# A change to a kernel

A Trainium2 kernel in raw Bass. Each change is traced through the code before it is run; then its result is given, and at the end why.

## The inputs

From the reference program:

~~~python
D_MODEL = 1024
BATCH = 1
SEQ = 256
DEPTH = 1
CHUNK = 64
MIX_W = D_MODEL
POOL_W = MIX_W // 2
CONV_W = MIX_W - POOL_W
POOL_WINDOWS = (2, 4, 8, 16)
N_POOL_GROUPS = len(POOL_WINDOWS)
POOL_GROUP_W = POOL_W // N_POOL_GROUPS
N_CONV_GROUPS = 4
CONV_K = 3
IN_PROJ_W = POOL_W + 3 * CONV_W
MEM_LEN = 256
N_XHEADS = 4
XHEAD_DIM = D_MODEL // N_XHEADS
N_EXPERTS = 32
TOP_K = 4
D_FF = D_MODEL
SWIGLU_LIMIT = 7.0
SWIGLU_ALPHA = 1.702
EXPERT_BLOCK = 256
RMS_EPS = 1e-5
kernel_name = "hybrid_pool_conv_xattn_moe_encoder"
_drawn_inputs = setup_inputs
def setup_inputs(seed: int = 0) -> dict:
    key = jax.random.key(seed)
    ks = jax.random.split(key, 24)
    f32 = jnp.float32
    nrm = lambda k, shape, scale: jax.random.normal(k, shape, f32) * scale
    gain = lambda k, shape: 1.0 + 0.05 * jax.random.normal(k, shape, f32)
    L = DEPTH
    return {
        "x": jax.random.normal(ks[0], (BATCH, SEQ, D_MODEL), f32),
        "mem": jax.random.normal(ks[1], (BATCH, MEM_LEN, D_MODEL), f32),
        "g_mix": gain(ks[2], (L, D_MODEL)),
        "w_in": nrm(ks[3], (L, D_MODEL, IN_PROJ_W), D_MODEL ** -0.5),
        "w_pool": nrm(ks[4], (L, N_POOL_GROUPS, POOL_GROUP_W, POOL_GROUP_W), POOL_GROUP_W ** -0.5),
        "pool_scale": 1.0 + 0.1 * jax.random.normal(ks[5], (L, POOL_W), f32),
        "conv_w": nrm(ks[6], (L, CONV_K, CONV_W), CONV_K ** -0.5),
        "w_out": nrm(ks[7], (L, MIX_W, D_MODEL), MIX_W ** -0.5),
        "g_xattn": gain(ks[8], (L, D_MODEL)),
        "g_mem": gain(ks[9], (L, D_MODEL)),
        "w_q": nrm(ks[10], (L, D_MODEL, D_MODEL), D_MODEL ** -0.5),
        "w_k": nrm(ks[11], (L, D_MODEL, D_MODEL), D_MODEL ** -0.5),
        "w_v": nrm(ks[12], (L, D_MODEL, D_MODEL), D_MODEL ** -0.5),
        "w_o": nrm(ks[13], (L, D_MODEL, D_MODEL), D_MODEL ** -0.5),
        "g_moe": gain(ks[14], (L, D_MODEL)),
        "w_router": nrm(ks[15], (L, D_MODEL, N_EXPERTS), D_MODEL ** -0.5),
        "b_router": nrm(ks[16], (L, N_EXPERTS), 0.01),
        "w_gate_up": nrm(ks[17], (L, N_EXPERTS, D_MODEL, 2 * D_FF), D_MODEL ** -0.5),
        "b_gate_up": nrm(ks[18], (L, N_EXPERTS, 2 * D_FF), 0.01),
        "w_down": nrm(ks[19], (L, N_EXPERTS, D_FF, D_MODEL), D_FF ** -0.5),
        "b_down": nrm(ks[20], (L, N_EXPERTS, D_MODEL), 0.01),
        "g_final": gain(ks[21], (D_MODEL,)),
    }
def setup_inputs(seed=0):
    import zlib
    import numpy as np
    out = dict(_drawn_inputs(seed))
    spreads = {}
    factors = {'g_xattn': 3.219,
     'g_mem': 4.112,
     'b_gate_up': 35.745,
     'b_down': 40.721,
     'g_moe': 2.812,
     'b_router': 7.214}
    for name, (base, spread) in spreads.items():
        noise = np.random.default_rng([zlib.crc32(name.encode()), seed]).standard_normal(out[name].shape)
        drawn = base * np.exp(spread * noise) if base else spread * noise
        out[name] = __import__('jax').numpy.asarray(drawn.astype(out[name].dtype))
    for name, factor in factors.items():
        out[name] = (out[name] * factor).astype(out[name].dtype)
    return out
~~~

## The kernel

This version passes the check below. Parts that the changes do not touch are left out, as marked.

~~~python
from contextlib import ExitStack
import numpy as np
import concourse.bass as bass
from concourse import mybir
F32 = mybir.dt.float32
F32R = mybir.dt.float32r
I32 = mybir.dt.int32
BF16 = mybir.dt.bfloat16
ALU = mybir.AluOpType
ACT = mybir.ActivationFunctionType
AX = mybir.AxisListType
P = 128
D = 1024
KC = D // P
SEQ = 256
TC = SEQ // P
HALF = 512
# ... lines 18 to 23 left out
E = 32
PARTS = 3
TOP_K = 4
CAP = 64
# ... lines 28 to 31 left out
FAR = 1e30
KB = 256
FRONT_RING = 8
CHUNK = 2048
# ... lines 36 to 42 left out
UNIT_SLOTS = (2, 3, 0, 1, 4, 5, 6, 7, 9, 10, 8)
RING = len(UNIT_SLOTS)
PAIRED_FROM, PAIRED_TO = 4 * RING, TOTAL - PER_EXPERT
PAIRS = RING // 2
def ring_plan():
    last, count, transfers, slot_of, full = {}, [0] * RING, [], [], []
    n = pair = 0
    while n < TOTAL:
        if n < PAIRED_FROM:
            into = [UNIT_SLOTS[n % RING]]
        else:
            into = list(UNIT_SLOTS[2 * (pair % PAIRS):2 * (pair % PAIRS) + 2])
            pair += 1
        wide = PAIRED_FROM <= n < PAIRED_TO and (True or n % PER_EXPERT < GATE_UP)
        for group in ([into] if wide else [[i] for i in into]):
# ... lines 58 to 60 left out
            for i in group:
                last[i] = n
                slot_of.append(i)
                full.append((group[0], count[group[0]]))
                n += 1
    return transfers, slot_of, full, count
TRANSFERS, SLOT_OF, FULL, SLOT_COUNT = ring_plan()
HI_BUFS, LO_BUFS = 4, 4
R_ORDER = {"w_v": (0, 1, 2, 3), "w_out": (0, 1, 2, 3), "w_o": (0, 2, 1, 3)}
ROW_MIX, ROW_XATTN, ROW_MOE, ROW_POOL, ROW_CONV, ROW_MEM = 0, 8, 16, 24, 28, 40
N_ROWS = 40
A_BANK = dict(u0=0, u1=1, C0=2, v0=3, d0=0, C1=4, v1=5, pool0=1, d1=0, B0=2, pool1=3, B1=0, k0=1, k1=0, k2=2, k3=3,
# ... lines 73 to 80 stand in the diff
def t_use(name):
    b = [name in uses for uses in T_USES].index(True)
    return b, T_USES[b].index(name) + 1
def program(nc, x, mem, g_mix, w_in, w_pool, pool_scale, conv_w, w_out, g_xattn, g_mem, w_q, w_k,
            w_v, w_o, g_moe, w_router, b_router, w_gate_up, b_gate_up, w_down, b_down, g_final, out):
    with ExitStack() as ctx:
        def sb(name, shape, dt=F32):
            return ctx.enter_context(nc.sbuf_tensor(name, shape, dt))
        def sem(name):
            return ctx.enter_context(nc.semaphore(name))
        base = (nc.sbuf_base + 63) // 64 * 64
        sb("arena", [P, 214 * KB])
# ... lines 93 to 116 left out
        h_rows, n_rows = at("h_rows", 144, [P, TC, D]), at("n_rows", 152, [P, TC, D])
        acc, out_rows = n_rows, h_rows
        c_buf = at("c_buf", 152, [P, 2, SEQ])
        bias_part = [at(f"bias_part{i}", 154 + 1.5 * i, [P, 3 * D // 4], BF16) for i in range(PARTS)]
        w_hi = [at(f"w_hi{i}", 160 + 4 * i, [P, CHUNK // 2], F32R) for i in range(HI_BUFS)]
        w_lo = [at(f"w_lo{i}", 176 + 4 * i, [P, CHUNK // 2], F32R) for i in range(LO_BUFS)]
        xg_sb = y_sb = at("xg_sb", 160, [P, HALF])
        xT = [at(f"xT{i}", 162 + 2 * i, [P, HALF]) for i in range(2)]
        g_sb = at("g_sb", 166, [P, SEQ])
        glu = act = at("glu", 167, [P, HALF])
        lin = at("lin", 169, [P, HALF])
        sig = actT = at("sig", 171, [P, HALF])
        sel = at("sel", 173, [P, TC, CAP])
        selg = [at(f"selg{i}", 173.5 + i, [P, TC, 2, CAP]) for i in range(2)]
        onehot = [at(f"onehot{i}", 175.5 + 0.125 * i, [PARTS * E, CAP], BF16) for i in range(2)]
        bias = at("bias", 208, [PARTS * E, 3 * D], BF16)
# ... lines 133 to 138 stand in the diff
        slot_no = sb("slot_no", [P, CAP])
        frame_no = sb("frame_no", [P, PAD])
        vec_rows = sb("vec_rows", [N_ROWS, P])
        mem_gain_rows = sb("mem_gain_rows", [KC, P])
        vec = sb("vec", [P, N_ROWS + KC])
        gain_moe = sb("gain_moe", [P, KC])
        wr_sb = sb("wr_sb", [P, KC, E])
        br_sb = sb("br_sb", [P, E])
        stat = sb("stat", [P, 5, 4, TC])
        eps = sb("eps", [P, 1])
        warm = sb("warm", [P, 1])
        smax = sb("smax", [P, 4, HEADS, TC])
        qscale = sb("qscale", [P, 2, TC])
# ... lines 152 to 158 stand in the diff
        place = sb("place", [P, TC, E + 1])
        cnt_i = sb("cnt_i", [1, E], I32)
        most_f = sb("most_f", [1, 1])
# ... lines 162 to 168 stand in the diff
        gain_in = sem("gain_in")
        x_in = [sem("x_in0"), sem("x_in1")]
        mem_in = [sem("mem_in0"), sem("mem_in1")]
        mem_gain_in, first_half_in, sel_rstd_ok = sem("mem_gain_in"), sem("first_half_in"), sem("sel_rstd_ok")
        vec_in, wp_in, wr_in, br_in, raw_in, bias_in, gfin_in = (
            sem(n) for n in ("vec_in", "wp_in", "wr_in", "br_in", "raw_in", "bias_in", "gfin_in"))
        w_hi_ok, w_lo_ok = sem("w_hi_ok"), sem("w_lo_ok")
        halves_used = sem("halves_used")
        chunks_used = sem("chunks_used")
        mem_rstd_ok, diag_ok = sem("mem_rstd_ok"), sem("diag_ok")
        hi_ok = sem("hi_ok")
# ... lines 180 to 186 stand in the diff
        mixed = sem("mixed")
        z_used = sem("z_used")
        h_added = sem("h_added")
        neg_max, exps, probs_ok = sem("neg_max"), sem("exps"), sem("probs_ok")
        route_neg, route_exp, masked = sem("route_neg"), sem("route_exp"), sem("masked")
        wr_gained = sem("wr_gained")
        qscale_ok = sem("qscale_ok")
        warmed = sem("warmed")
        ranked, counted, routed = sem("ranked"), sem("counted"), sem("routed")
        link = sem("link")
# ... lines 197 to 202 stand in the diff
        sc_full, sc_added = sem("sc_full"), sem("sc_added")
        end_squares, end_link, stored = sem("end_squares"), sem("end_link"), sem("stored")
        end_root, end_out = sem("end_root"), sem("end_out")
        MIXED_FOR = (2, 2, 5, 5, 3, 3, 6, 6)
        block = ctx.enter_context(nc.Block())
        def columns(w, c):
            return w[0].rearrange("(k p) n -> p k n", p=P)[:, :, 256 * c:256 * (c + 1)]
        def rows(w, c):
            return w[0, 256 * c:256 * (c + 1), :].rearrange("(a p) n -> p a n", p=P)
# ... lines 212 to 217 left out
        first = {name: [n for n, _ in front].index(name) for name in ("w_in", "w_k", "w_out", "w_v", "w_q", "w_o")}
# ... lines 219 to 242 left out
        def row_complete(eng, use, i):
            if i < 3:
                eng.wait_ge(row_full, 3 * ("w_v", "w_out", "w_o").index(use) + i + 1)
            else:
                eng.wait_ge(halves_used, 2 * (first[use] + 4))
# ... lines 248 to 272 left out
        def _(sp):
# ... lines 274 to 277 left out
            for q, (_, src) in enumerate(front):
# ... lines 279 to 292 left out
                if q == first["w_q"]:
                    sp.wait_ge(bias_split, 2 * PARTS - 1)
                    for i in range(PARTS):
                        part = bias[E * i:E * (i + 1), :]
# ... lines 297 to 305 left out
            for slot in LOAD_ORDER[1:]:
# ... lines 307 to 320 left out
                elif slot == 6:
                    sp.wait_ge(lg_full, TC)
                load_unit(UNIT_SLOTS.index(slot))
            most = load_most(sp)
            for n, into, used_up in TRANSFERS:
                if n >= RING:
# ... lines 327 to 329 left out
                    else:
                        sp.dma_start(pair_slots[into[0]][:], expert_source(n // PER_EXPERT, n % PER_EXPERT, wide=2)) \
                            .then_inc(big_full[into[0]], 16)
# ... lines 333 to 339 left out
            for c in range(TC):
                for half in range(2):
                    part = slice(half * HALF, (half + 1) * HALF)
                    sp.wait_ge(end_out, 2 * c + half + 1)
                    sp.dma_start(out[0, P * c:P * (c + 1), part], out_rows[:, c, part]).then_inc(stored, 16)
            sp.wait_ge(stored, 16 * TC * 2)
        @block.gpsimd
        def _(pool):
            pool.memset(ident[:], 0.0).then_inc(cleared, 1)
            pool.memset(tri[:], 1.0).then_inc(cleared, 1)
            pool.wait_ge(cleared, 2)
            pool.affine_select(out=ident[:], in_=ident[:], compare_op=ALU.not_equal, fill=1.0, base=0,
                               pattern=[[-1, P]], channel_multiplier=1).then_inc(consts, 1)
            pool.affine_select(out=tri[:], in_=tri[:], compare_op=ALU.is_gt, fill=0.0, base=0,
                               pattern=[[1, P]], channel_multiplier=-1).then_inc(consts, 1)
            pool.memset(ones[:], 1.0).then_inc(consts, 1)
            pool.memset(eps[:], EPS).then_inc(consts, 1)
            pool.iota(frame_no[:], pattern=[[1, PAD]], base=1, channel_multiplier=0,
                      allow_small_or_imprecise_dtypes=True).then_inc(consts, 1)
            pool.memset(expert_id[:, E:E + 2], 0.0).then_inc(consts, 1)
            pool.wait_ge(consts, 6)
            for i in range(PARTS):
                pool.tensor_copy(expert_id[E * i:E * (i + 1), 0:E], ident[E * i:E * (i + 1), E * i:E * (i + 1)]).then_inc(consts, 1)
                pool.wait_ge(consts, 6 + i + 1)
            pool.memset(z_pad[:, :, 0:2], 0.0).then_inc(consts, 1)
            pool.iota(slot_no[:], pattern=[[1, CAP]], base=1, channel_multiplier=0,
                      allow_small_or_imprecise_dtypes=True).then_inc(consts, 1)
# ... lines 367 to 372 stand in the diff
                ins.then_inc(cleared, 1)
                pool.wait_ge(cleared, 2 + steps[0])
            for g, w in enumerate(WINDOWS):
                inside, later = band[:, g, 0:SEQ], band[:, g, SEQ:SEQ + P]
                step(pool.memset(later, 1.0 / w))
                step(pool.memset(band[:, g, PAD:SEQ], 1.0 / w))
                pool.wait_ge(counts_ok, g + 1)
                for part, n in ((later, P), (inside, SEQ)):
                    step(pool.affine_select(out=part, in_=part, compare_op=ALU.is_ge, fill=0.0, base=0,
                                            pattern=[[1, n]], channel_multiplier=-1))
                    step(pool.affine_select(out=part, in_=part, compare_op=ALU.is_ge, fill=0.0, base=w - 1,
                                            pattern=[[-1, n]], channel_multiplier=1))
                step(pool.tensor_tensor(later, later, ident[:], ALU.subtract))
                pool.tensor_tensor(inside[:, 0:P], inside[:, 0:P], ident[:], ALU.subtract).then_inc(banded, 1)
            b, n = t_use("x3")
            pool.wait_ge(t_full[b], n)
            pool.wait_ge(raw_in, 32)
            for i in range(PARTS):
                if i:
                    pool.tensor_tensor(bias_raw[:], bias_raw[:], bias_part[i - 1][:], ALU.subtract).then_inc(bias_split, 1)
# ... lines 393 to 399 stand in the diff
                b, n = t_use(name)
                if n > 1:
                    pe.wait_ge(t_free[b], n - 1)
                return ps[:, bank_t[b], :], t_full[b]
            def transpose_rows(name, src, pair):
                bank, done = t_begin(f"{name}{pair}")
                for c in range(2):
                    for t in range(TC):
                        k = 2 * pair + c
                        mm = pe.transpose(bank[:, c * SEQ + t * P:c * SEQ + (t + 1) * P],
                                          src[:, t, k * P:(k + 1) * P], ident[:])
                mm.then_inc(done, 1)
            def keep_clock(n):
                for _ in range(n):
                    pe.matmul(ps[:, bank_row[3], 0:P], ident[:], ident[:], start=True, stop=True)
# ... lines 415 to 424 left out
            def column_half(bank, j, src_hi, src_lo):
                hi, lo = (w[:].rearrange("p (k n) -> p k n", k=KC) for w in split_half(j))
                pe.wait_ge(w_hi_ok, j + 1)
                for n, (w, src) in enumerate(((hi, src_hi), (hi, src_lo), (lo, src_hi))):
                    if n == 2:
                        pe.wait_ge(w_lo_ok, j + 1)
                    for k in range(KC):
                        mm = pe.matmul(bank[:, (j % 2) * SEQ:(j % 2 + 1) * SEQ], w[:, k, :], src[:, k, :],
                                       start=(n == 0 and k == 0), stop=(n == 2 and k == KC - 1),
                                       skip_group_check=True)
                mm.then_inc(halves_used, 1)
# ... lines 436 to 439 left out
            def project_u(i):
                bank = a_begin(f"u{i}")
                for f in range(2):
# ... lines 443 to 445 left out
                    for n, (w, src) in enumerate(((hi, hn_hi), (hi, hn_lo), (lo, hn_hi))):
                        if n == 2:
                            pe.wait_ge(w_lo_ok, j + 1)
                        for k in range(4):
                            for t in range(TC):
                                mm = pe.matmul(bank[:, t * SEQ:(t + 1) * SEQ], src[:, 4 * f + k, t * P:(t + 1) * P], w[:, k, :],
                                               start=(f == 0 and n == 0 and k == 0 and t == 0), stop=(f == 1 and n == 2 and k == 3),
                                               skip_group_check=True)
                    mm.then_inc(halves_used, 1)
            def pool_frames(i):
# ... lines 456 to 458 left out
                for g in range(2):
                    cols = slice(g * P, (g + 1) * P)
                    pe.matmul(bank[:, g * SEQ:(g + 1) * SEQ], u_rows[:, i, 0, cols], band[:, 2 * i + g, 0:SEQ],
                              start=True, stop=False, skip_group_check=True)
                    mm = pe.matmul(bank[:, g * SEQ + P:(g + 1) * SEQ], u_rows[:, i, 1, cols], band[:, 2 * i + g, SEQ:SEQ + P],
# ... lines 464 to 551 left out
            def scores(h):
# ... lines 553 to 557 left out
                for t in range(TC):
                    for a in range(2):
                        mm = pe.matmul(bank[:, t * SEQ:(t + 1) * SEQ], qT[:, 2 * h + a, t * P:(t + 1) * P],
                                       kT[:, 2 * h + a, :], start=(a == 0), stop=(a == 1), skip_group_check=True)
                mm.then_inc(a_full, 1)
            def turn_probs(h):
                bank, done = t_begin(f"P{h}")
                pe.wait_ge(probs_ok, h + 1)
                for m in range(TC):
                    for t in range(TC):
                        mm = pe.transpose(bank[:, m * SEQ + t * P:m * SEQ + (t + 1) * P],
                                          probs[:, t, h, m * P:(m + 1) * P], ident[:])
                mm.then_inc(done, 1)
            def attend(h):
                bank = a_begin(f"o{h}")
                b, n = t_use(f"P{h}")
                pe.wait_ge(t_free[b], n)
                if h == 0:
                    pe.wait_ge(row_free, 4)
                for f in range(2):
                    for m in range(TC):
                        mm = pe.matmul(bank[:, f * SEQ:(f + 1) * SEQ],
                                       v_rows[:, m, (2 * h + f) * P:(2 * h + f + 1) * P], probsT[:, h, m, :],
                                       start=(m == 0), stop=(m == TC - 1), skip_group_check=True)
                mm.then_inc(a_full, 1)
# ... lines 583 to 595 left out
            def transpose_frames(g):
                bank, done = t_begin(f"g{g}")
                t, quad = g // 2, g % 2
                for i in range(4):
                    k = 4 * quad + i
                    mm = pe.transpose(bank[:, i * P:(i + 1) * P], h_rows[:, t, k * P:(k + 1) * P], ident[:])
                mm.then_inc(done, 1)
            def logits(g):
                b, n = t_use(f"g{g}")
                pe.wait_ge(t_free[b], n)
                t, quad = g // 2, g % 2
                for k in range(4 * quad, 4 * quad + 4):
                    mm = pe.matmul(ps[:, t, 0:E], gT[:, k, t * P:(t + 1) * P], wr_sb[:, k, :],
                                   start=(k == 0), stop=(k == KC - 1), skip_group_check=True)
                if quad == 1:
                    mm.then_inc(lg_full, 1)
            pe.wait_ge(h_added, 6)
# ... lines 613 to 630 stand in the diff
                for t in range(TC):
                    for half in range(2):
                        mm = pe.matmul(ps[CAP * half:CAP * (half + 1), bank_xg, :], sel_rstd[:, t, :],
# ... lines 634 to 655 stand in the diff
                        lhsT = xT[par][:, j * P + CAP * (c // 2):j * P + CAP * (c // 2 + 1)]
                        for bank in range(2):
                            for half in range(2):
                                cols = w[:, a * CHUNK + bank * D:a * CHUNK + (bank + 1) * D]
                                mm = pe.matmul(ps[CAP * half:CAP * (half + 1), bank, :], lhsT, columns_of(cols, half),
                                               start=False, stop=(c == GATE_UP - 1 and a == 1), skip_group_check=True)
                    mm.then_inc(chunks_used, 1)
                    if c == 0 and between is not None:
                        between()
            def turn_gates(s, par, ahead=1):
                pe.wait_ge(selg_ok, s + ahead)
                for t in range(TC):
                    mm = pe.transpose(ps[:, bank_t[1], t * P:(t + 1) * P],
                                      selg[par][:, t, :, :].rearrange("p d s -> p (d s)"), ident[:])
                mm.then_inc(gT_full, 1)
            def turn_act(s):
                pe.wait_ge(act_ok, s + 1)
                pe.wait_ge(g_ok, s + 1)
                for j in range(4):
                    mm = pe.transpose(ps[:, bank_t[1], j * P:(j + 1) * P], act[:].rearrange("s (p r) -> s r p", r=4)[:, j, :], ident[:])
                mm.then_inc(aT_full, 1)
            def bias_down(par):
                for half in range(2):
                    pe.matmul(ps[CAP * half:CAP * (half + 1), bank_y, :], onehot[par][:],
                              bias[:, 2 * D + half * HALF:2 * D + (half + 1) * HALF], start=True, stop=False,
                              skip_group_check=True)
            def down(s, wait_chunk):
                pe.wait_ge(aT_ok, s + 1)
                for h in range(DOWN):
                    w = wait_chunk(GATE_UP + h)
                    for r in range(4):
                        lhsT = actT[:, r * P + CAP * h:r * P + CAP * (h + 1)]
                        for half in range(2):
                            mm = pe.matmul(ps[CAP * half:CAP * (half + 1), bank_y, :], lhsT,
                                           w[:, r * D + half * HALF:r * D + (half + 1) * HALF], start=False,
                                           stop=(h == DOWN - 1 and r == 3), skip_group_check=True)
                    mm.then_inc(chunks_used, 1)
            def scatter(s):
                pe.wait_ge(y_ok, s + 1)
                for t in range(TC):
                    for half in range(2):
                        rws = slice(CAP * half, CAP * (half + 1))
# ... lines 698 to 715 stand in the diff
                turn_act(s)
                turn_tokens(s + 1)
                down(s, ring_chunk)
            scatter(E - 1)
            def again(b, e, k):
                s = k + E
                def ring_chunk(c):
                    pe.wait_ge(big_full[UNIT_SLOTS[c]], k * 16 + 16 * (SLOT_COUNT[UNIT_SLOTS[c]] + 1))
                    return slots[UNIT_SLOTS[c]][:]
                gather(s + 1)
                turn_tokens(s + 1)
                gate_up(s, 0, ring_chunk, ahead=2)
# ... lines 728 to 734 left out
        def _(act_e):
            def copy(dst, src, done):
                act_e.activation(dst, src, ACT.Copy).then_inc(done, 1)
            def fetch_table(fn):
                fetched[0] += 1
                act_e.activation(warm[:], ones[:, 0:1], fn).then_inc(warmed, 1)
                act_e.wait_ge(warmed, fetched[0])
            fetched = [0]
            def square(n, c, src, junk, done):
                act_e.activation(junk[:, c, :], src[:, c, :], ACT.Square, scale=D ** -0.5,
                                 accum_out=stat[:, n - 1, 0, c:c + 1]).then_inc(done, 1)
            def root_of(n):
                act_e.wait_ge(squares, TC * n)
                act_e.activation(stat[:, n - 1, 1, :], stat[:, n - 1, 0, :], ACT.Sqrt, bias=eps[:]).then_inc(root, 1)
            def t_out(name, fn):
                b, n = t_use(name)
                act_e.wait_ge(t_full[b], n)
                fn(ps[:, bank_t[b], :], t_free[b])
            def with_gain(dst, row, pair):
                def fn(bank, done):
                    for c in range(2):
                        k = 2 * pair + c
                        ins = act_e.activation(dst[:, k, :], bank[:, c * SEQ:(c + 1) * SEQ], ACT.Copy,
                                               scale=vec[:, row + k:row + k + 1])
                    ins.then_inc(done, 1)
                return fn
            def a_out(name, dst):
                bank, done = a_complete(act_e, name)
# ... lines 763 to 808 left out
            for i in range(4):
                r = row_complete(act_e, "w_v", i)
                act_e.activation(v_rows[:, r % 2, (r // 2) * HALF:(r // 2 + 1) * HALF], ps[:, bank_row[r], :], ACT.Copy,
                                 scale=stat[:, 1, 2, r % 2:r % 2 + 1]).then_inc(row_free, 1)
# ... lines 813 to 835 left out
            def softmax(h):
# ... lines 837 to 839 left out
                for t in range(TC):
                    ins = act_e.activation(probs[:, t, h, :], ps[:, A_BANK[f"s{h}"], t * SEQ:(t + 1) * SEQ], ACT.Exp,
# ... lines 842 to 849 left out
            def turned(h):
# ... lines 851 to 860 left out
            def frames_out(g):
                b, n = t_use(f"g{g}")
                act_e.wait_ge(t_full[b], n)
# ... lines 864 to 866 left out
            act_e.wait_ge(bias_in, 16 * 2 * PARTS)
# ... lines 868 to 875 left out
            for t in range(TC):
                act_e.activation(ex[:, t, :], lg[:, t, 0:E], ACT.Exp, bias=small[:, 0, t:t + 1]).then_inc(route_exp, 1)
            def tokens_out(s):
                act_e.wait_ge(xg_full, s + 1)
                copy(xg_sb[:], ps[:, bank_xg, :], xg_ok)
            def sigmoid(s):
                act_e.wait_ge(glu_ok, s + 1)
                act_e.activation(sig[:], glu[:], ACT.Sigmoid, scale=ALPHA).then_inc(sig_ok, 1)
            def gates_out(s):
                act_e.wait_ge(gT_full, s + 1)
                copy(g_sb[:], ps[:, bank_t[1], 0:SEQ], g_ok)
            def act_out(s):
                act_e.wait_ge(aT_full, s + 1)
                copy(actT[:], ps[:, bank_t[1], :], aT_ok)
            def y_out(s):
# ... lines 891 to 897 stand in the diff
                tokens_out(s + 1)
                gates_out(s)
                act_out(s)
                y_out(s)
            def again(b, e, k):
                s = k + E
                tokens_out(s + 1)
                sigmoid(s)
                gates_out(s)
# ... lines 907 to 910 left out
            for c in range(TC):
# ... lines 912 to 914 left out
                act_e.activation(stat[:, 4, 1, c:c + 1], stat[:, 4, 0, c:c + 1], ACT.Sqrt, bias=eps[:]).then_inc(end_root, 1)
        @block.vector
        def _(dve):
            links = [0]
            def linked(ins):
                links[0] += 1
                ins.then_inc(link, 1)
                dve.wait_ge(link, links[0])
# ... lines 923 to 933 left out
            def normalise(n, times):
                linked(dve.tensor_scalar(n_rows[:, 0, :], h_rows[:, 0, :], stat[:, n - 1, 2, 0:1], None, ALU.mult))
                dve.tensor_scalar(n_rows[:, 1, :], h_rows[:, 1, :], stat[:, n - 1, 2, 1:2], None, ALU.mult).then_inc(scaled, 1)
                dve.wait_ge(scaled, times)
            def t_with_gain(name, dst, row, pair):
                b, n = t_use(f"{name}{pair}")
                dve.wait_ge(t_full[b], n)
                gain = vec[:, row + 2 * pair:row + 2 * pair + 2].unsqueeze(2).broadcast_to([P, 2, SEQ])
# ... lines 942 to 944 left out
            def lo_tiles(name, pair, dst_hi, dst, row):
                b, _ = t_use(f"{name}{pair}")
                dve.wait_ge(hi_ok, HI_ORDER.index(f"{name}{pair}") + 1)
                for c in range(2):
                    k = 2 * pair + c
                    ins = dve.scalar_tensor_tensor(out=dst[:, k, :], in0=ps[:, bank_t[b], c * SEQ:(c + 1) * SEQ],
# ... lines 951 to 1055 left out
            def add_rows(use):
                for i in range(4):
                    r = row_complete(dve, use, i)
                    part = h_rows[:, r % 2, (r // 2) * HALF:(r // 2 + 1) * HALF]
# ... lines 1060 to 1071 left out
            dve.tensor_scalar(qscale[:, 0, :], stat[:, 2, 2, :], HEAD_DIM ** -0.5, None, ALU.mult).then_inc(qscale_ok, 1)
# ... lines 1073 to 1077 left out
            def largest(h):
                bank, _ = a_complete(dve, f"s{h}")
                linked(dve.tensor_reduce(smax[:, 0, h, :], bank.rearrange("p (c m) -> p c m", c=TC), AX.X, ALU.max))
                dve.tensor_tensor(smax[:, 1, h, :], smax[:, 0, h, :], qscale[:, 1, :], ALU.mult).then_inc(neg_max, 1)
            def scale_probs(h):
# ... lines 1083 to 1085 left out
                dve.tensor_scalar(probs[:, 1, h, :], probs[:, 1, h, :], smax[:, 3, h, 1:2], None, ALU.mult).then_inc(probs_ok, 1)
            def turned(h):
                b, n = t_use(f"P{h}")
                dve.wait_ge(t_full[b], n)
                dve.tensor_copy(probsT[:, h, :, :], ps[:, bank_t[b], :].rearrange("p (c t) -> p c t", c=TC)).then_inc(t_free[b], 1)
            def out_head(h):
                bank, done = a_complete(dve, f"o{h}")
                dve.wait_ge(hi_ok, HI_ORDER.index(f"o{h}") + 1)
                dve.tensor_tensor(hn_lo[:, 2 * h:2 * h + 2, :], bank.rearrange("p (a b) -> p a b", a=2),
                                  hn_hi[:, 2 * h:2 * h + 2, :].bitcast(F32), ALU.subtract).then_inc(done, 1)
# ... lines 1096 to 1103 left out
            gain = vec[:, ROW_MOE:ROW_MOE + KC].unsqueeze(2).broadcast_to([P, KC, E])
            dve.tensor_tensor(wr_sb[:], wr_sb[:], gain, ALU.mult).then_inc(wr_gained, 1)
            add_rows("w_o")
            def frames_out(g):
                b, n = t_use(f"g{g}")
                dve.wait_ge(t_full[b], n)
                t, quad = g // 2, g % 2
                dve.tensor_copy(gT[:, 4 * quad:4 * quad + 4, t * P:(t + 1) * P],
                                ps[:, bank_t[b], :].rearrange("p (k t) -> p k t", k=4)).then_inc(t_free[b], 1)
            frames_out(0), frames_out(2)
            find_rstd(4)
            def linked_pair(step):
                for t in range(TC):
# ... lines 1117 to 1130 stand in the diff
            def gates():
                dve.wait_ge(route_exp, TC)
                linked_pair(lambda t: dve.scalar_tensor_tensor(out=gate[:, t, 0:E], in0=ex[:, t, :], scalar=1.0,
                                                               in1=mask[:, t, :], op0=ALU.mult, op1=ALU.mult,
                                                               accum_out=small[:, 1, t:t + 1]))
                linked(dve.reciprocal(small[:, 2, :], small[:, 1, :]))
                linked_pair(lambda t: dve.tensor_scalar(gate[:, t, 0:E], gate[:, t, 0:E], small[:, 2, t:t + 1], None,
                                                        ALU.mult))
            def places():
                dve.wait_ge(ranked, 1)
                ranks = ps[:, 0, 0:TC * E].rearrange("p (c e) -> p c e", c=TC)
                linked(dve.scalar_tensor_tensor(out=place[:, :, 0:E], in0=ranks, scalar=1.0, in1=mask[:],
                                                op0=ALU.add, op1=ALU.mult))
            def counts():
                dve.wait_ge(counted, 1)
                number = ps[0:1, 1, 0:E]
# ... lines 1147 to 1153 stand in the diff
                    dve.scalar_tensor_tensor(out=sel[:], in0=at, scalar=float(shift), in1=slots, op0=ALU.subtract,
# ... lines 1155 to 1161 stand in the diff
                dve.tensor_tensor(sel_rstd[:], sel[:], rstd, ALU.mult).then_inc(sel_rstd_ok, 1)
            def weigh(s, e, par):
                for d in range(2):
                    ins = dve.tensor_tensor(selg[par][:, :, d, :], sel[:],
                                            gate[:, :, bass.ds(e, 1)].broadcast_to([P, TC, CAP]), ALU.mult)
                ins.then_inc(selg_ok, 1)
                dve.wait_ge(selg_ok, s + 1)
            def tokens_out(s, par):
                dve.wait_ge(xT_full, s + 1)
                gain = gain_moe[:].rearrange("p (h j) -> p j h", h=2).unsqueeze(3).broadcast_to([P, 4, 2, CAP])
                dve.tensor_tensor(xT[par][:].rearrange("p (j h s) -> p j h s", j=4, h=2),
                                  ps[:, bank_t[0], :].rearrange("p (j h s) -> p j h s", j=4, h=2), gain,
                                  ALU.mult).then_inc(xT_ok, 1)
            def activate(s):
                dve.wait_ge(chunks_used, s * PER_EXPERT + GATE_UP)
                dve.tensor_scalar(glu[:], ps[:, 0, :], LIMIT, None, ALU.min).then_inc(glu_ok, 1)
                dve.tensor_scalar(lin[:], ps[:, 1, :], LIMIT, -LIMIT, ALU.min, ALU.max).then_inc(step_link, 1)
                dve.wait_ge(glu_ok, s + 1)
                dve.wait_ge(step_link, s * 2 + 1)
                dve.scalar_tensor_tensor(out=lin[:], in0=lin[:], scalar=1.0, in1=glu[:], op0=ALU.add, op1=ALU.mult).then_inc(step_link, 1)
                dve.wait_ge(step_link, s * 2 + 2)
                dve.wait_ge(sig_ok, s + 1)
                dve.tensor_tensor(act[:], lin[:], sig[:], ALU.mult).then_inc(act_ok, 1)
            def add_back(s, before=acc):
                for t in range(TC):
                    b = 4 if t == 0 else 2
                    dve.wait_ge(sc_full, s * TC + t + 1)
# ... lines 1189 to 1202 stand in the diff
                normalise_selected(s + 1)
                weigh(s + 1, s + 1, par)
                activate(s)
                tokens_out(s + 1, par)
            prepare_and_activate(0, 1)
            add_back(0, before=h_rows)
            prepare_and_activate(1, 0)
            with dve.Fori(1, E // 2) as turn:
# ... lines 1211 to 1225 left out
            def end_linked(ins):
                ends[0] += 1
                ins.then_inc(end_link, 1)
# ... lines 1229 to 1231 left out
            for c in range(TC):
# ... lines 1233 to 1235 left out
                for half in range(2):
                    part = slice(half * HALF, (half + 1) * HALF)
                    dve.scalar_tensor_tensor(out=out_rows[:, c, part], in0=acc[:, c, part],
                                             scalar=stat[:, 4, 2, c:c + 1], in1=gfin[:, part], op0=ALU.mult,
                                             op1=ALU.mult).then_inc(end_out, 1)
# ... lines 1241 to 1255 left out
~~~

## The check

Each version is built for the chip and then run in the instruction-level simulator with its race detector on. The run must end, and the outputs must be finite and agree with the reference within bounds. A version can fail by a data race, a semaphore race, a deadlock, NaN or inf, wrong values, a read of memory that it has not written, or a refusal by the build. The simulator fills memory that was never written with NaN and refuses most reads of bytes that still belong to an earlier tile. The race detector takes semaphore waits and drains, with what follows from them, as order. Queue order serves between TensorE's matmuls and transposes, except in the row-tile case below; on another engine it does not order a compute instruction's write after an earlier compute instruction's read, whatever the distance. It also counts as data races, when nothing orders them, two engines on one PSUM bank and 32-partition quadrant, reads included; two matmuls from different row tiles of one tiling mode into one bank and quadrant; and two Pool instructions in which different Q7 cores both read or both write the same 16 partitions, the cores being counted from each operand's start partition. A wait on an engine's compute instruction covers its earlier compute instructions. Most reads of SBUF or PSUM bytes last written under another tensor's name are refused, padding included.

## Change 1, to the kernel above

~~~diff
--- before.py
+++ after.py
@@ -73,8 +73,8 @@
               q0=4, q1=5, s0=0, q2=1, s1=2, q3=3, s2=4, s3=5, o0=0, o1=1, o2=0, o3=1, logits=0)
 A_USES = list(A_BANK)
 FIRST_AFTER_ROWS = {"C0": 0, "v0": 1, "C1": 2, "v1": 3, "k2": 0, "k3": 1, "q0": 2, "q1": 3}
-T_USES = [["mem0", "x0", "x2", "scale", "h0", "h2", "P0", "P2", "g0", "g2"],
-          ["vecm", "mem1", "vec", "x1", "x3", "h1", "h3", "P1", "P3", "g1", "g3"], ["mem2"], ["mem3"]]
+T_USES = [["mem0", "x0", "x2", "scale", "h0", "h2", "P0", "P2", "g0"],
+          ["vecm", "mem1", "vec", "x1", "x3", "h1", "h3", "P1", "P3", "g1"], ["mem2"], ["mem3"], ["g2"], ["g3"]]
 HI_ORDER = [f"{name}{i}" for name in ("mem", "x", "h", "o") for i in range(4)]
 def a_uses(bank, upto):
     return sum(A_BANK[n] == bank for n in A_USES[:A_USES.index(upto) + 1])
@@ -133,6 +133,7 @@
         h_squares = at("h_squares", 0, [P, TC, D])
         ident = sb("ident", [P, P])
         tri = sb("tri", [P, P])
+        tri_16, ones_16 = sb("tri_16", [P, P], BF16), sb("ones_16", [P, P], BF16)
         sel_rstd = sb("sel_rstd", [P, TC, CAP])
         expert_id = sb("expert_id", [PARTS * E, E + 2], BF16)
         ones = sb("ones", [P, P])
@@ -152,7 +153,7 @@
         lg = sb("lg", [P, TC, E + 8])
         top = sb("top", [P, TC, 8])
         marked = sb("marked", [P, TC, E + 8])
-        mask = sb("mask", [P, TC, E])
+        mask = sb("mask", [P, TC, E], BF16)
         ex = sb("ex", [P, TC, E])
         small = sb("small", [P, 3, TC])
         gate = sb("gate", [P, TC, E + 1])
@@ -162,7 +163,7 @@
         most_i = sb("most_i", [1, 1], I32)
         ps = ctx.enter_context(nc.psum_tensor("ps", [P, 8, HALF], F32))
         bank_row = (2, 3, 4, 5)
-        bank_t = (6, 7, 0, 1)
+        bank_t = (6, 7, 0, 1, 2, 4)
         bank_xg, bank_y = 2, 3
         slot_full = [sem(f"slot_full{i}") for i in range(FRONT_RING)]
         big_full = [sem(f"big_full{i}") for i in range(RING)]
@@ -180,7 +181,7 @@
         cleared, consts, counts_ok, banded = sem("cleared"), sem("consts"), sem("counts_ok"), sem("banded")
         bias_split = sem("bias_split")
         a_full, a_free = sem("a_full"), [sem(f"a_free{i}") for i in range(6)]
-        t_full, t_free = ([sem(f"{n}{i}") for i in range(4)] for n in ("t_full", "t_free"))
+        t_full, t_free = ([sem(f"{n}{i}") for i in range(6)] for n in ("t_full", "t_free"))
         lg_full = sem("lg_full")
         row_full, row_free = sem("row_full"), sem("row_free")
         squares, root, scaled = sem("squares"), sem("root"), sem("scaled")
@@ -197,6 +198,7 @@
         step_link = sem("step_link")
         onehot_ok, sel_ok, selg_ok = sem("onehot_ok"), sem("sel_ok"), sem("selg_ok")
         xg_full, xg_ok, xT_full, xT_ok = sem("xg_full"), sem("xg_ok"), sem("xT_full"), sem("xT_ok")
+        early_xg_ok, early_xT_full, early_xT_ok = sem("early_xg_ok"), sem("early_xT_full"), sem("early_xT_ok")
         gT_full, g_ok = sem("gT_full"), sem("g_ok")
         glu_ok, sig_ok, act_ok = sem("glu_ok"), sem("sig_ok"), sem("act_ok")
         aT_full, aT_ok, y_ok = sem("aT_full"), sem("aT_ok"), sem("y_ok")
@@ -367,6 +369,8 @@
             pool.memset(gate[:, :, E:E + 1], 0.0).then_inc(consts, 1)
             pool.memset(place[:, :, E:E + 1], 0.0).then_inc(consts, 1)
             pool.memset(lg[:, :, E:E + 8], -FAR).then_inc(consts, 1)
+            pool.memset(ones_16[:], 1.0).then_inc(consts, 1)
+            pool.tensor_copy(tri_16[:], tri[:]).then_inc(consts, 1)
             steps = [0]
             def step(ins):
                 steps[0] += 1
@@ -393,7 +397,7 @@
                     pool.wait_ge(bias_split, 2 * i)
                 pool.tensor_copy(bias_part[i][:], bias_raw[:]).then_inc(bias_split, 1)
                 pool.wait_ge(bias_split, 2 * i + 1)
-        N_CONSTS = 11 + PARTS
+        N_CONSTS = 13 + PARTS
         @block.tensor
         def _(pe):
             def t_begin(name):
@@ -613,18 +617,18 @@
             transpose_frames(0), transpose_frames(1)
             pe.wait_ge(h_added, 8)
             pe.wait_ge(wr_gained, 1)
-            transpose_frames(2), logits(0)
-            transpose_frames(3), logits(1)
-            logits(2), logits(3)
-            keep_clock(8)
+            transpose_frames(2), transpose_frames(3)
+            for g in range(4):
+                logits(g)
+            keep_clock(3)
             pe.wait_ge(masked, TC)
             bank = ps[:, 0, :]
-            pe.matmul(bank[:, 0:E], tri[:], mask[:, 0, :], start=True, stop=True, skip_group_check=True)
-            pe.matmul(bank[:, E:2 * E], ones[:], mask[:, 0, :], start=True, stop=False, skip_group_check=True)
-            pe.matmul(bank[:, E:2 * E], tri[:], mask[:, 1, :], start=False, stop=True,
+            pe.matmul(bank[:, 0:E], tri_16[:], mask[:, 0, :], start=True, stop=True, skip_group_check=True)
+            pe.matmul(bank[:, E:2 * E], ones_16[:], mask[:, 0, :], start=True, stop=False, skip_group_check=True)
+            pe.matmul(bank[:, E:2 * E], tri_16[:], mask[:, 1, :], start=False, stop=True,
                       skip_group_check=True).then_inc(ranked, 1)
-            pe.matmul(ps[:, 1, 0:E], ones[:], mask[:, 0, :], start=True, stop=False, skip_group_check=True)
-            pe.matmul(ps[:, 1, 0:E], ones[:], mask[:, 1, :], start=False, stop=True,
+            pe.matmul(ps[:, 1, 0:E], ones_16[:], mask[:, 0, :], start=True, stop=False, skip_group_check=True)
+            pe.matmul(ps[:, 1, 0:E], ones_16[:], mask[:, 1, :], start=False, stop=True,
                       skip_group_check=True).then_inc(counted, 1)
             def gather(s):
                 pe.wait_ge(sel_rstd_ok, s + 1)
@@ -634,22 +638,29 @@
                                        h_rows[:, t, half * HALF:(half + 1) * HALF], start=(t == 0), stop=(t == TC - 1),
                                        skip_group_check=True)
                 mm.then_inc(xg_full, 1)
-            def turn_tokens(s):
+            def turn_tokens(s, first=False):
                 pe.wait_ge(xg_ok, s + 1)
                 for j in range(4):
+                    if first and j == 2:
+                        mm.then_inc(early_xT_full, 1)
                     mm = pe.transpose(ps[:, bank_t[0], j * P:(j + 1) * P], xg_sb[:].rearrange("s (p a) -> s a p", a=4)[:, j, :], ident[:])
                 mm.then_inc(xT_full, 1)
             def columns_of(w, half):
                 return w.rearrange("k (p h q) -> k p h q", h=2, q=4)[:, :, half, :]
-            def gate_up(s, par, wait_chunk, ahead=1, between=None):
+            def bias_gate_up(s, par, ahead=1):
                 pe.wait_ge(onehot_ok, s + ahead)
                 for bank in range(2):
                     for half in range(2):
                         pe.matmul(ps[CAP * half:CAP * (half + 1), bank, :], onehot[par][:],
                                   columns_of(bias[:, bank * D:(bank + 1) * D], half), start=True, stop=False,
                                   skip_group_check=True)
-                pe.wait_ge(xT_ok, s + ahead)
+            def gate_up(s, par, wait_chunk, ahead=1, between=None, first=False):
+                if not first:
+                    bias_gate_up(s, par, ahead)
+                    pe.wait_ge(xT_ok, s + ahead)
                 for c in range(GATE_UP):
+                    if first and c < 2:
+                        pe.wait_ge(xT_ok if c else early_xT_ok, 1)
                     w = wait_chunk(c)
                     for a in range(2):
                         j = 2 * (c % 2) + a
@@ -698,18 +709,19 @@
                         mm = pe.matmul(ps[:, (4 if t == 0 else 2) + half, :], g_sb[rws, t * P:(t + 1) * P],
                                        y_sb[rws, :], start=True, stop=True, skip_group_check=True)
                     mm.then_inc(sc_full, 1)
+            pe.wait_ge(bias_in, 16 * 2 * PARTS)
             gather(0)
-            keep_clock(4)
-            turn_tokens(0)
-            pe.wait_ge(bias_in, 16 * 2 * PARTS)
             most = load_most(pe)
+            bias_gate_up(0, 0)
+            pe.wait_ge(early_xg_ok, 1)
+            turn_tokens(0, first=True)
             for s in range(E):
                 def ring_chunk(c, s=s):
                     return expert_chunk(pe, s * PER_EXPERT + c)
                 def scatter_last(s=s):
                     if s > 0:
                         scatter(s - 1)
-                gate_up(s, s % 2, ring_chunk, between=scatter_last)
+                gate_up(s, s % 2, ring_chunk, between=scatter_last, first=s == 0)
                 gather(s + 1)
                 turn_gates(s, s % 2)
                 bias_down(s % 2)
@@ -891,7 +903,8 @@
                 act_e.wait_ge(chunks_used, s * PER_EXPERT + PER_EXPERT)
                 copy(y_sb[:], ps[:, bank_y, :], y_ok)
             fetch_table(ACT.Sigmoid)
-            tokens_out(0)
+            act_e.wait_ge(xg_full, 1)
+            copy(xg_sb[:, 0:HALF // 2], ps[:, bank_xg, 0:HALF // 2], xg_ok)
             most = load_most(act_e)
             with act_e.Fori(0, E) as s:
                 sigmoid(s)
@@ -1117,14 +1130,15 @@
                     step(t).then_inc(link, 1)
                 links[0] += TC
                 dve.wait_ge(link, links[0])
-            dve.wait_ge(lg_full, TC)
             dve.wait_ge(br_in, 16)
-            linked_pair(lambda t: dve.scalar_tensor_tensor(out=lg[:, t, 0:E], in0=ps[:, t, 0:E], scalar=stat[:, 3, 2, t:t + 1],
-                                                           in1=br_sb[:], op0=ALU.mult, op1=ALU.add))
-            linked_pair(lambda t: dve.max(top[:, t, :], lg[:, t, 0:E]))
-            linked(dve.memset(top[:, :, TOP_K:8], -FAR))
-            linked_pair(lambda t: dve.match_replace(marked[:, t, :], top[:, t, :], lg[:, t, :], FAR))
+            dve.tensor_copy(onehot[0][:], expert_id[:, 0:1].broadcast_to([PARTS * E, CAP])).then_inc(onehot_ok, 1)
             for t in range(TC):
+                dve.wait_ge(lg_full, t + 1)
+                linked(dve.scalar_tensor_tensor(out=lg[:, t, 0:E], in0=ps[:, t, 0:E], scalar=stat[:, 3, 2, t:t + 1],
+                                                in1=br_sb[:], op0=ALU.mult, op1=ALU.add))
+                linked(dve.max(top[:, t, :], lg[:, t, 0:E]))
+                linked(dve.memset(top[:, t, TOP_K:8], -FAR))
+                linked(dve.match_replace(marked[:, t, :], top[:, t, :], lg[:, t, :], FAR))
                 dve.tensor_scalar(mask[:, t, :], marked[:, t, 0:E], FAR, None, ALU.is_equal).then_inc(masked, 1)
             dve.tensor_scalar(small[:, 0, :], top[:, :, 0], -1.0, None, ALU.mult).then_inc(route_neg, 1)
             dve.wait_ge(masked, TC)
@@ -1147,7 +1161,7 @@
                 linked(dve.tensor_copy(cnt_i[:], number))
                 linked(dve.tensor_reduce(most_f[:], number, AX.X, ALU.max))
                 dve.tensor_copy(most_i[:], most_f[:]).then_inc(routed, 1)
-            def select(s, e, par, shift=0):
+            def select(s, e, par, shift=0, first=False):
                 at = place[:, :, bass.ds(e, 1)].broadcast_to([P, TC, CAP])
                 slots = slot_no[:].unsqueeze(1).broadcast_to([P, TC, CAP])
                 if shift:
@@ -1155,7 +1169,8 @@
                                              op1=ALU.is_equal).then_inc(sel_ok, 1)
                 else:
                     dve.tensor_tensor(sel[:], slots, at, ALU.is_equal).then_inc(sel_ok, 1)
-                dve.tensor_copy(onehot[par][:], expert_id[:, bass.ds(e, 1)].broadcast_to([PARTS * E, CAP])).then_inc(onehot_ok, 1)
+                if not first:
+                    dve.tensor_copy(onehot[par][:], expert_id[:, bass.ds(e, 1)].broadcast_to([PARTS * E, CAP])).then_inc(onehot_ok, 1)
             def normalise_selected(s):
                 dve.wait_ge(sel_ok, s + 1)
                 rstd = stat[:, 3, 2, :].unsqueeze(2).broadcast_to([P, TC, CAP])
@@ -1189,14 +1204,28 @@
                     dve.tensor_tensor(acc[:, t, :].rearrange("p (a n) -> p a n", a=2), ps[:, b:b + 2, :],
                                       before[:, t, :].rearrange("p (a n) -> p a n", a=2), ALU.add).then_inc(sc_added, 1)
                 dve.wait_ge(sc_added, s * TC + TC)
+            def select_first():
+                for t in range(TC):
+                    ins = dve.scalar_tensor_tensor(out=sel_rstd[:, t, :], in0=slot_no[:], scalar=place[:, t, 0:1],
+                                                   in1=stat[:, 3, 2, t:t + 1].broadcast_to([P, CAP]), op0=ALU.is_equal,
+                                                   op1=ALU.mult)
+                ins.then_inc(sel_rstd_ok, 1)
+            def first_tokens_out():
+                gain = gain_moe[:].rearrange("p (h j) -> p j h", h=2).unsqueeze(3).broadcast_to([P, 4, 2, CAP])
+                into, turned = (v.rearrange("p (j h s) -> p j h s", j=4, h=2) for v in (xT[0][:], ps[:, bank_t[0], :]))
+                for js, full, done in ((slice(0, 2), early_xT_full, early_xT_ok), (slice(2, 4), xT_full, xT_ok)):
+                    dve.wait_ge(full, 1)
+                    dve.tensor_tensor(into[:, js], turned[:, js], gain[:, js], ALU.mult).then_inc(done, 1)
             places()
-            select(0, 0, 0)
-            normalise_selected(0)
+            select_first()
+            counts()
+            select(0, 0, 0, first=True)
             gates()
-            counts()
+            dve.wait_ge(xg_full, 1)
+            dve.tensor_copy(xg_sb[:, HALF // 2:], ps[:, bank_xg, HALF // 2:]).then_inc(early_xg_ok, 1)
+            dve.wait_ge(gain_in, 16)
+            first_tokens_out()
             weigh(0, 0, 0)
-            dve.wait_ge(gain_in, 16)
-            tokens_out(0, 0)
             most = load_most(dve)
             def prepare_and_activate(s, par):
                 select(s + 1, s + 1, par)
~~~

### Trace

1. Hunks in order.
- T_USES: g2 and g3 move to new lists 4 and 5.
- New bf16 tiles `tri_16`, `ones_16`; `mask` becomes bf16.
- `bank_t` gains banks 2 and 4; `t_full`/`t_free` grow to 6.
- New semaphores `early_xg_ok`, `early_xT_full`, `early_xT_ok`.
- Pool: memset of `ones_16`, copy `tri` to `tri_16`; N_CONSTS 11+3 to 13+3.
- PE: four transposes before four `logits`; rank and count matmuls in bf16; `turn_tokens(first)`; `bias_gate_up` split out and, for expert 0, issued after `load_most`.
- ACT: first token copy covers only columns 0:256 of bank `bank_xg`.
- DVE: routing per t, early `onehot[0]`, `select_first`, copy of columns 256:512 of bank `bank_xg`, `first_tokens_out`, `counts` moved up.

2. Count of `consts`. Before: 2 affine_selects, ones, eps, frame_no, expert_id memset = 6; 3 copies = 9; z_pad, slot_no = 11; gate, place, lg = 14 = 11+3. Two more give 16 = 13+3, which agrees with the new constant.

3. Is the read of `tri` by `pool.tensor_copy(tri_16[:], tri[:])` ordered? The `tri` affine_select is the second increment of `consts`. `pool.wait_ge(consts, 6)` stands before any further increments are issued, so 6 needs all six, and the write is complete. Both operands start at partition 0, so each core keeps its own 16 partitions. `ones_16` is a fresh tile with a single writer. The lines where PE waits on N_CONSTS are left out.

4. bf16 operands. `mask` is written by `tensor_scalar(... ALU.is_equal)` with values 0 and 1, exact in bf16. The matmuls take bf16 on both sides and write fp32 to PSUM; sums reach at most 256. In bank 0 the second matmul's `start=True` clears the bits of the first's columns, whose group is already finished, and the third accumulates on columns 32:64 that the second set. The ranks come out as before.

5. g2 into bank 2, g3 into bank 4. `t_use("g2")` = (4, 1), `t_use("g3")` = (5, 1); n = 1, so `t_begin` does not wait. Banks 2 to 5 are `bank_row`, read by `add_rows("w_o")`. Does PE overwrite them early? `pe.wait_ge(h_added, 8)` precedes both transposes; two uses of four rows give 8, if each add increments `h_added`, in lines left out. `logits(2)` waits `t_free[4] >= 1`, raised by DVE `frames_out(2)`; `logits(3)` waits `t_free[5] >= 1` from the ACT `frames_out`, whose increment is left out. `keep_clock` writes bank 5, untouched by these.

6. Routing per t. t = 0: `dve.wait_ge(lg_full, 1)` follows `logits(1)`; DVE reads bank 0 while `logits(2)`, `logits(3)` write bank 1: different banks. t = 1 waits for 2 and reads bank 1. The rank matmuls into banks 0 and 1 wait `masked >= 2`, which follows both reads. `small[:, 0, :]` reads `top`, whose writers were each `linked`. This part holds.

7. Early `onehot[0]`. It is the first increment of `onehot_ok`, and `select(first=True)` skips its copy, so the count is still one for expert 0. Its bytes at 175.5 lie in the arena just below `w_lo` at 176; `w_hi[3]` spans 172 to 176 on the same scale and so overlaps it. DVE has passed `add_rows("w_o")`, where `row_complete` for i = 3 waits `halves_used >= 2 * (first["w_o"] + 4)`, which covers those weight reads if w_o is the last front weight; the list is left out.

8. `bias_gate_up(0, 0)` writes banks 0 and 1 with `start=True`. Are `places` (bank 0) and `counts` (bank 1) finished? DVE runs `places()`, then `counts()`, which ends in `then_inc(routed, 1)`. PE calls `load_most(pe)` first. Its body is left out, so whether it waits on `routed` is not shown.

9. `select_first` reads `place` after the `linked` write in `places`, and raises `sel_rstd_ok` to 1; `gather(0)` waits for 1. `select(0, ...)` raises `sel_ok` to 1, and `normalise_selected(1)` later waits for 2, so those counts keep step. Does `weigh(0, 0, 0)` read `sel` in order, with `dve.wait_ge(sel_ok, 1)` removed? `gates()` has `linked` waits on later DVE instructions, and such a wait covers the earlier ones. Closed by those waits.

10. Bank 2 after `gather(0)`. `bank_xg` = 2. The gather writes `ps[0:64, 2, :]` and `ps[64:128, 2, :]`, and its last matmul raises `xg_full` to 1. Two readers now follow:
- ACT: `act_e.wait_ge(xg_full, 1)`, then `copy(xg_sb[:, 0:HALF // 2], ps[:, bank_xg, 0:HALF // 2], xg_ok)`: columns 0:256, partitions 0 to 127.
- DVE: `dve.wait_ge(xg_full, 1)`, then `dve.tensor_copy(xg_sb[:, HALF // 2:], ps[:, bank_xg, HALF // 2:])`: columns 256:512, partitions 0 to 127.
A bank holds 512 fp32 values, so both halves lie in bank 2, on all four quadrants.

11. Does anything order these two reads? On DVE, between the `xg_full` wait and the copy there is no line. Before it, the wait on ACT is `dve.wait_ge(route_exp, TC)` in `gates()`, raised by the Exp activations, which ACT issues before `fetch_table(ACT.Sigmoid)` and before its copy. DVE never waits on `xg_ok` here. On ACT, the copy follows `warmed` and `xg_full` only; `load_most(act_e)` comes after the copy, and ACT does not wait on `early_xg_ok`. `xg_full` depends on `sel_rstd_ok`, raised before the DVE copy. The DVE copy raises only the new `early_xg_ok`, whose single wait is on PE. So neither read precedes the other.

12. The Trainium skill, page "PSUM — Partial Sum Buffer", states that ScalarE and VectorE on one bank and quadrant collide even when both only read and even on disjoint columns. The check counts this pairing as a data race. The pair is unordered on every schedule.

13. Remaining places. `turn_tokens(0, first=True)` reads `xg_sb` after `early_xg_ok >= 1` and `xg_ok >= 1`, so both halves are written. It raises `early_xT_full` on the j = 1 transpose, then writes columns 256:512 of bank 6 with j = 2, 3, while DVE, released by `early_xT_full`, reads columns 0:256 of bank 6 on the same quadrants. Nothing orders them: a second bank conflict, PE against DVE. `gate_up(first=True)` waits `early_xT_ok` for c = 0 (j = 0, 1) and `xT_ok` for c = 1 (j = 2, 3); every new semaphore has one increment and one wait for 1, with no cycle.

14. Weighing. Counts, dtypes and waits give no deadlock or refusal in the printed lines. Two conflicts are certain: ACT and DVE on bank 2 (step 11), met first, and PE and DVE on bank 6 (step 13), met afterwards. The forecast is a data race on PSUM bank 2.

Verdict before the run: it fails with a data race (chance of passing: 3 in 100).

### Result

The version failed with a data race.

~~~text
PsumBankConflict: PSUM bank conflict (core 0): Activation READ(ps) and the earlier DVE READ(ps) both use PSUM bank 2, partitions 0-31, and nothing orders them: the earlier instruction is DVE instruction #205 and engine Activation is only synchronized with DVE instructions through #195.
Prior Instruction I-6339 : DVE TensorCopy wait:S[xg_full]>=1 out=[dt.float32@xg_sb_92_set+256:[[512, 128], [1, 256]]] in=[dt.float32@ps_set+1280:[[4096, 128], [1, 256]]]  update:S[early_xg_ok]++1
Current Instruction I-5672 : ACT Activation wait:S[xg_full]>=1 out=[dt.float32@xg_sb_92_set:[[512, 128], [1, 256]]] in=[dt.float32@ps_set+1024:[[4096, 128], [1, 256]], 0, 1, 0] func=ActivationFunctionType.Copy  update:S[xg_ok]++1
~~~

## Trying a fix

Step 11 found it: the message's pair is the Activation copy at `ps_set+1024` and DVE instruction #205 at `ps_set+1280`, both in bank 2, with Activation synchronized only through #195. Step 13's bank 6 pair needs the same cure: a separate bank for each half.

~~~diff
--- before.py
+++ after.py
@@ -631,11 +631,13 @@
             pe.matmul(ps[:, 1, 0:E], ones_16[:], mask[:, 1, :], start=False, stop=True,
                       skip_group_check=True).then_inc(counted, 1)
-            def gather(s):
+            def gather(s, first=False):
                 pe.wait_ge(sel_rstd_ok, s + 1)
+                wide = HALF // 2 if first else HALF
                 for t in range(TC):
                     for half in range(2):
-                        mm = pe.matmul(ps[CAP * half:CAP * (half + 1), bank_xg, :], sel_rstd[:, t, :],
-                                       h_rows[:, t, half * HALF:(half + 1) * HALF], start=(t == 0), stop=(t == TC - 1),
-                                       skip_group_check=True)
+                        for lo in range(0, HALF, wide):
+                            mm = pe.matmul(ps[CAP * half:CAP * (half + 1), bank_y if lo else bank_xg, lo:lo + wide],
+                                           sel_rstd[:, t, :], h_rows[:, t, half * HALF + lo:half * HALF + lo + wide],
+                                           start=(t == 0), stop=(t == TC - 1), skip_group_check=True)
                 mm.then_inc(xg_full, 1)
             def turn_tokens(s, first=False):
@@ -644,5 +646,6 @@
                     if first and j == 2:
                         mm.then_inc(early_xT_full, 1)
-                    mm = pe.transpose(ps[:, bank_t[0], j * P:(j + 1) * P], xg_sb[:].rearrange("s (p a) -> s a p", a=4)[:, j, :], ident[:])
+                    bank = bank_t[1] if first and j >= 2 else bank_t[0]
+                    mm = pe.transpose(ps[:, bank, j * P:(j + 1) * P], xg_sb[:].rearrange("s (p a) -> s a p", a=4)[:, j, :], ident[:])
                 mm.then_inc(xT_full, 1)
             def columns_of(w, half):
@@ -711,5 +714,5 @@
                     mm.then_inc(sc_full, 1)
             pe.wait_ge(bias_in, 16 * 2 * PARTS)
-            gather(0)
+            gather(0, first=True)
             most = load_most(pe)
             bias_gate_up(0, 0)
@@ -1213,6 +1216,8 @@
             def first_tokens_out():
                 gain = gain_moe[:].rearrange("p (h j) -> p j h", h=2).unsqueeze(3).broadcast_to([P, 4, 2, CAP])
-                into, turned = (v.rearrange("p (j h s) -> p j h s", j=4, h=2) for v in (xT[0][:], ps[:, bank_t[0], :]))
-                for js, full, done in ((slice(0, 2), early_xT_full, early_xT_ok), (slice(2, 4), xT_full, xT_ok)):
+                into, early, late = (v.rearrange("p (j h s) -> p j h s", j=4, h=2)
+                                     for v in (xT[0][:], ps[:, bank_t[0], :], ps[:, bank_t[1], :]))
+                for js, turned, full, done in ((slice(0, 2), early, early_xT_full, early_xT_ok),
+                                               (slice(2, 4), late, xT_full, xT_ok)):
                     dve.wait_ge(full, 1)
                     dve.tensor_tensor(into[:, js], turned[:, js], gain[:, js], ALU.mult).then_inc(done, 1)
@@ -1223,5 +1228,5 @@
             gates()
             dve.wait_ge(xg_full, 1)
-            dve.tensor_copy(xg_sb[:, HALF // 2:], ps[:, bank_xg, HALF // 2:]).then_inc(early_xg_ok, 1)
+            dve.tensor_copy(xg_sb[:, HALF // 2:], ps[:, bank_y, HALF // 2:]).then_inc(early_xg_ok, 1)
             dve.wait_ge(gain_in, 16)
             first_tokens_out()
~~~

ACT now reads bank 2 and DVE bank 3; PE writes the late transposes to bank 7 while DVE reads bank 6. Bank 3 is next written by `bias_down(0)` and bank 7 by `turn_gates(0)`, both behind PE's waits on `early_xg_ok` and `xT_ok`. Semaphore counts stay. The remaining risk is a fault hidden in left-out lines, such as `load_most(pe)` not ordering `counts` before `bias_gate_up(0, 0)`. A pass is likely. Chance of passing: 84 in 100.

The patched version passed the check.

The pass confirms that the two bank conflicts are gone in the simulator; the patched version was not run on a chip. The patch cures the fault: each pair now uses two banks, no wait was added, and both overlaps stay. It gives up compactness: `gather(0, first=True)` issues eight matmuls in place of four. The bank 7 hunk was not tested alone, and no run had reported bank 6.

## Why change 1 failed

The deciding rule comes from the Trainium skill, page "PSUM — Partial Sum Buffer": two engines on one bank and quadrant collide, reads and disjoint columns included. Before the change, `tokens_out(0)` made a single ACT copy of the whole bank with no DVE reader, and the DVE read of the transposes waited on `xT_full`, raised after all four.

By that page a chip is harmed when the reads overlap: the run ends with status 1004, and colliding readers mostly get wrong data.

The trace in hindsight. Steps 10 to 12 decided it, and the run named exactly that pair. The bank 6 conflict of step 13 was never reported by a run, but the patched version moves the j = 2, 3 transposes off that bank. Steps 3, 5, 7 and 8 rested in part on left-out lines: the N_CONSTS wait, the `h_added` increments, the increment of the ACT `frames_out`, the front list and the body of `load_most`. The patch leaves that code as it was, and the patched version passed, so those doubts close for the simulator's check, not for the chip.

To carry over. When a PSUM evacuation is split by columns between ScalarE and VectorE, or starts while TensorE is still writing the rest, work out the bank and quadrant of each access. Disjoint columns in one bank and quadrant still need a wait between the engines, or a different bank or quadrant.
